# Transformer block: differential and sliding-window attention, then a convolutional feed-forward

A Trainium2 kernel in Tile, and a series of changes to it. Each change is traced through the code, then its result is given.

The kernel runs one transformer block on a 1024 by 1024 activation, with channels on partitions and tokens along the free axis. Float32 operands are split: `nc.scalar.copy` rounds a high `F32R` part, a subtraction leaves the low part, and TensorE accumulates products of the parts in PSUM. In attention, `da_step` and `sw_step` take tiles of scores from `psS`, add a distance bias and reduce on VectorE, exponentiate on ScalarE and transpose the result on TensorE; it is then multiplied by the value parts. The feed-forward down product in `down` is cut into seven block products named in `STAGES`, which accumulate into PSUM chains and are folded into `x3`. Tile derives the semaphores from tile accesses and hands out pool slots, while `issue_after` and `add_manual_dep` add chosen orderings.

## The inputs

The reference program's inputs, by name, type and shape:

~~~text
x: float32 [1, 1024, 1024]
norm_mix_w: float32 [1, 1024]
w_in: float32 [1, 1024, 4352]
lambda_q1: float32 [1, 64]
lambda_k1: float32 [1, 64]
lambda_q2: float32 [1, 64]
lambda_k2: float32 [1, 64]
subln_w: float32 [1, 128]
sinks: float32 [1, 8]
w_br_da: float32 [1, 512, 1024]
w_br_sw: float32 [1, 512, 1024]
w_mix_out: float32 [1, 1024, 1024]
norm_ffn_w: float32 [1, 1024]
w_up: float32 [1, 1024, 5632]
conv_w: float32 [1, 3, 5632]
conv_b: float32 [1, 5632]
w_down: float32 [1, 2816, 1024]
norm_final_w: float32 [1024]
~~~

## The kernel

This version passes the check below. Parts that the changes do not touch are left out, as marked.

~~~python
import math
from contextlib import ExitStack, nullcontext
import numpy as np
import concourse.bass as bass
import concourse.tile as tile
from concourse import mybir
from concourse.masks import make_identity
F32 = mybir.dt.float32
F32R = mybir.dt.float32r
AF = mybir.ActivationFunctionType
ALU = mybir.AluOpType
PSUM = bass.MemoryType.PSUM
DRAM = bass.MemoryType.DRAM
P = 128
D = 1024
T = 1024
KC = D // P
NB = T // P
H2 = 512
DFF = 2816
NF = DFF // P
EPS = 1e-6
RAW = 3
HP, HPB, HR = 7, 13, 11
STORE = (1, 6)
DEFER = (2, 4)
HK = NF // 2
CUTS = ((0, 6), (6, 11))
LPAD, RPAD = 480, 480
LAM_INIT = 0.2
STAGES = ("P1", "P2", "P5", "P6", "P3", "P7", "P4")
HALVES = ((2,), (0, 0, 0, 0, 1, 0, 1, 0), (0, 0, 0, 0, 1, 0, 1, 0), (0, 0, 0, 0, 1, 0, 1, 0), (0, 0, 0, 1, 1, 0, 1, 0), (1, 0, 1, 0, 1, 0, 1, 0), (0, 0, 1, 0, 1, 0, 1, 0), (4,))
NEGMASK = 1e30
C_NM, C_NF, C_NO, C_CB, C_CW, C_SUB, C_QS, C_SINK, C_LAM = 0, 8, 16, 24, 68, 200, 201, 205, 213
NVEC = C_LAM + 256
class Trunk:
    def __init__(self, tc, ins, out):
        self.tc, self.nc = tc, tc.nc
        (self.xT, self.w_in, self.w_br, self.w_mix, self.w_up, self.w_dn,
         self.vecs_d, self.bias_d) = ins
        self.out = out
        self.uid = 0
        self.stores = []
        self.uw = None
        self.front = None
        self.hs, self.defer, self.late = {}, [], []
    def name(self, s):
        self.uid += 1
        return f"{s}_{self.uid}"
    def tl(self, pool, shape, tag, dt=F32, **kw):
        return pool.tile(shape, dt, tag=tag, name=self.name(tag), **kw)
    def next_w(self, n=2):
        self.ahead(n)
        return self.wq.pop(0)
    def ahead(self, n):
        while len(self.wq) < n and self.wsrc and (self.wsrc[0][1] != "pair" or self.uw):
            src, nk, *eng = self.wsrc.pop(0)
            if nk == "pair":
                first, skip = eng or (False, 0)
                self.wq.append(self.split_pair(*self.sum_pair(src, first), skip))
            else:
                self.wq.append(self.load_w(src, nk, *eng))
        for i in range(min(2, len(self.wsrc)) if self.deep else 0):
            if len(self.wsrc[i]) == 2:
                self.wsrc[i] += None, None, self.load_raw(*self.wsrc[i])
    def sums_of(self):
        nc, d = self.nc, self.sd
        row = lambda m, r: self.w_dn[m].rearrange("p k c -> p (k c)")[:, r * HK * P:(r + 1) * HK * P]
        copy = lambda n, src: lambda m: nc.sync.dma_start(d[n][m], src(m))
        add = lambda n, o, r: lambda m: nc.gpsimd.dma_start(d[n][m], row(m + o, r), accum_op=ALU.add)
        for step in (copy("P5", lambda m: row(m + 4, 0)), copy("P7", lambda m: row(m + 4, 0)), add("P5", 4, 1), add("P7", 0, 0),
                     copy("P6", lambda m: d["P5"][m]), add("P6", 0, 0), copy("P3", lambda m: d["P6"][m]), add("P3", 0, 1)):
            for m in range(4):
                step(m)
                yield
    def sum_pair(self, src, first=False, idle=None):
        nc = self.nc
        g = self.tl(self.wp, [P, 2, 4, P], "raw", bufs=RAW)
        nc.sync.dma_start(g.rearrange("p a k c -> p (a k) c"), src[0])
        v = self.tl(self.wp, [P, 2, 4, P], "raw", bufs=RAW) if first and not idle else self.tl(self.uw, [P, 2, 4, P], idle or "rv", bufs=2)
        self.sync = nc.sync.dma_start(v.rearrange("p a k c -> p (a k) c"), src[1]).ins
        sa, sb = (self.tl(self.sfp[0], [P, 2, 4, P], self.sfp[1]) for _ in range(2))
        tt = nc.gpsimd.tensor_tensor
        tt(sa[:, 0], v[:, 0], v[:, 1], ALU.add)
        tt(sa[:, 1], sa[:, 0], g[:, 0], ALU.subtract)
        tt(sb[:, 0], g[:, 0], v[:, 0], ALU.subtract)
        self.sum = tt(sb[:, 1], g[:, 1], sa[:, 1], ALU.subtract).ins
        return g, v, sa, sb
    def split_pair(self, g, v, sa, sb, skip=0, end=4):
        nc = self.nc
        ops = {}
        for pool, h, l, src, names in ((self.wp, "wh", "wl", g, ("A11", "A12")), (self.uw, "sh", "sl", sa, ("S1", "S2")),
                                       (self.uw, "sh", "sl", sb, ("S3", "S4")), (self.wp, "wh", "wl", v[:, 1:2], ("A22",)))[skip:end]:
            n = len(names)
            hi = self.tl(pool, [P, n, 4, P], h, F32R)
            cast = nc.scalar.copy(hi, src)
            lo = self.tl(pool, [P, n, 4, P], l, F32R)
            low = nc.vector.tensor_tensor(lo, src, hi.bitcast(F32), ALU.subtract)
            if src is g:
                self.front = cast.ins, low.ins
            for i, name in enumerate(names):
                ops[name] = hi[:, i], lo[:, i]
        return ops
    def load_raw(self, src, nk):
        raw = self.tl(self.wp, [P, nk, P], "raw", bufs=RAW)
        self.nc.sync.dma_start(raw.rearrange("p (m k) c -> p m k c", m=src.shape[1]) if len(src.shape) == 4 else raw, src)
        return raw
    def load_w(self, src, nk=KC, eng=None, pool=None, raw=None):
        nc = self.nc
        if raw is None:
            raw = self.load_raw(src, nk)
        pool, h, l = pool or (self.wp, "wh", "wl")
        wh = self.tl(pool, [P, nk, P], h, F32R)
        self.hi = nc.scalar.copy(wh, raw)
        wl = self.tl(pool, [P, nk, P], l, F32R)
        self.lo = (eng or nc.vector).tensor_tensor(wl, raw, wh.bitcast(F32), ALU.subtract)
        return wh, wl
    def mm3_both(self, ps, w, act, kcs=range(KC), late=(), o=0):
        kcs = list(kcs)
        early = [k for k in kcs if k not in late]
        for ks in (early, list(late)):
            for hf in range(2):
                if ks:
                    self.mm3(ps[:, hf * H2:(hf + 1) * H2], w, act, hf, ks, ks[0] == kcs[0], ks[-1] == kcs[-1], o)
# ... lines 125 to 133 left out
    def col_sums(self, ps, sqs, n, c0):
        for b in range(n):
            for k, sq in enumerate(sqs):
                self.nc.tensor.matmul(ps[:, c0 + b:c0 + b + 1], sq[:, b * P:(b + 1) * P], self.ones,
                                      start=k == 0, stop=k == len(sqs) - 1)
    def rstd_cols(self, ssq_ps, n, width):
        nc = self.nc
        ms = self.tl(self.st, [P, 8], "ms")
        nc.vector.tensor_scalar(ms[:, :n], ssq_ps[:, :n], 1.0 / width, EPS, ALU.mult, ALU.add)
        rs = self.tl(self.st, [P, 8], "rs", bufs=2)
        self.pow = nc.gpsimd.tensor_tensor(rs[:, :n], ms[:, :n], self.mhalf[:, :n], ALU.pow)
        return rs
    def spread(self, ps, rs, b0, n=4):
        for b in range(n):
            self.nc.tensor.transpose(ps[:, b * P:(b + 1) * P], rs[:, b0 + b:b0 + b + 1].to_broadcast([P, P]), self.ident)
    def run(self):
        nc, tc = self.nc, self.tc
        with ExitStack() as ctx:
            for side, n in (("left", LPAD), ("right", RPAD)):
                pad = ctx.enter_context(tc.tile_pool(name=f"pad_{side}", bufs=1, side=side))
                pad.tile([P, n // 4], F32, name=f"pad_{side}_t")
            self.cp = ctx.enter_context(tc.tile_pool(name="cp", bufs=1))
            self.st = ctx.enter_context(tc.tile_pool(name="st", bufs=4))
            self.dp = ctx.enter_context(tc.tile_pool(name="dp", bufs=1, space=DRAM))
            self.ident = self.cp.tile([P, P], F32, name="ident")
            make_identity(nc, self.ident)
            self.ones = self.cp.tile([P, 1], F32, name="ones")
            nc.gpsimd.memset(self.ones, 1.0)
            self.mhalf = self.cp.tile([P, 8], F32, name="mhalf")
            nc.gpsimd.memset(self.mhalf, -0.5)
            self.vecs = self.cp.tile([P, NVEC], F32, name="vecs")
            warm = self.cp.tile([P, 1], F32, name="warm")
            nc.scalar.dma_start(self.vecs[:, C_NM:C_NM + KC], self.vecs_d[:, C_NM:C_NM + KC])
            self.warm = lambda: nc.scalar.activation(warm, self.ones, AF.Exp)
            self.rstd = self.cp.tile([P, T], F32, name="rstd")
            self.gd = self.dp.tile([16, P, T], F32, name="gd")
            self.x2d = self.dp.tile([8, P, T], F32, name="x2d")
            self.hd = self.dp.tile([NF, P, T], F32, name="hd")
            self.yd = self.dp.tile([8, P, T], F32, name="yd")
            self.sd = {n: self.dp.tile([4, P, HK * P], F32, name="sd" + n) for n in ("P5", "P6", "P3", "P7")}
            self.wp = ctx.enter_context(tc.tile_pool(name="wp", bufs=2))
            self.qd = self.dp.tile([18, 2, P, T], F32, name="qd")
            self.xctx = ExitStack()
            self.xp = self.xctx.enter_context(tc.tile_pool(name="xp", bufs=1, side="right", reuse_waits="tile"))
# ... lines 178 to 180 left out
            self.psS = self.pctx.enter_context(tc.tile_pool(name="psS", bufs=2, space=PSUM, reuse_waits="tile"))
            self.psT = self.pctx.enter_context(tc.tile_pool(name="psT", bufs=2, space=PSUM, reuse_waits="tile"))
            self.psG = self.pctx.enter_context(tc.tile_pool(name="psG", bufs=2, space=PSUM, reuse_waits="tile"))
            gctx = ExitStack()
            self.gpool = gctx.enter_context(tc.tile_pool(name="gp", bufs=2, reuse_waits="tile"))
# ... lines 186 to 211 left out
    def project(self):
        nc, tc = self.nc, self.tc
        self.xh = [self.xp.tile([P, T], F32R, name=f"xh{k}") for k in range(KC)]
        self.xl = [self.xp.tile([P, T], F32R, name=f"xl{k}") for k in range(KC)]
        self.xact = lambda kc, hf: (self.xh[kc][:, hf * H2:(hf + 1) * H2], self.xl[kc][:, hf * H2:(hf + 1) * H2])
        with ExitStack() as ctx:
            e = ctx.enter_context
            psA = self.psT = e(tc.tile_pool(name="psA", bufs=8, space=PSUM, reuse_waits="tile"))
            tx = e(tc.tile_pool(name="tx", bufs=1, side="right", reuse_waits="tile"))
            self.uw = e(tc.tile_pool(name="uwa", bufs=2, reuse_waits="tile"))
            self.sfp = e(tc.tile_pool(name="sfa", bufs=2, reuse_waits="tile")), "sf"
            ts = [[[tx.tile([P, T], F32R, name=f"t{n}{p}{k}") for p in "hl"] for n in ("13", "42")] for k in range(4)]
# ... lines 224 to 228 left out
            def blocks(n, kcs):
                wh, wl = ws[n]
                for kc in kcs:
                    for hf in range(2):
                        xh, xl = self.xact(kc, hf)
                        nc.tensor.matmul(ps[n][hf], wh[:, kc, :], xh, start=kc == 0, stop=False)
                        nc.tensor.matmul(ps[n][hf], wh[:, kc, :], xl, start=False, stop=False)
                        nc.tensor.matmul(ps[n][hf], wl[:, kc, :], xh, start=False, stop=kc == rows[-1])
            def diffs(k):
                (a, a2), (b, b2) = ([xr[r][:, hf * H2:(hf + 1) * H2] for hf in range(2)] for r in (k, k + 4))
                tt = nc.vector.tensor_tensor
                tt(a, a2, a, ALU.subtract)
                tt(a2, b2, a2, ALU.subtract)
                tt(b2, b2, a, ALU.subtract)
                tt(b, b2, b, ALU.subtract)
            def parts(k):
                for n, r in enumerate((k, k + 4)):
                    self.split(*ts[k][n], xr[r])
# ... lines 247 to 253 left out
            for _ in range(8):
                nc.tensor.matmul(ps[2][1], zero[:, :P], zero, start=True, stop=True)
            def fetch(n, k0, k1, eng=None):
                src, raw = (t[:, :, k0:k1] for t in w3[n][:2])
                (eng or nc.sync).dma_start(raw, src)
            def piece(n, k0, k1):
                raw, wh, wl = (t[:, :, k0:k1] for t in w3[n][1:])
                nc.scalar.copy(wh, raw)
                nc.vector.tensor_tensor(wl, raw, wh.bitcast(F32), ALU.subtract)
            with tc.tile_pool(name="xrp", bufs=6, reuse_waits="tile") as xrp:
                def fetch_x(kc, a=0, b=T):
                    if a == 0:
                        xr[kc] = self.tl(xrp, [P, T], "xr")
                    nc.sync.dma_start(xr[kc][:, a:b], self.xT[kc, :, a:b])
                def cut(kc, a=0, b=T):
                    x = xr[kc][:, a:b]
                    nc.scalar.mul(self.xh[kc][:, a:b], x, wcol(kc))
                    nc.vector.scalar_tensor_tensor(self.xl[kc][:, a:b], x, wcol(kc), self.xh[kc][:, a:b].bitcast(F32), ALU.mult, ALU.subtract)
                def load(kc):
                    fetch_x(kc)
                    cut(kc)
                    for n in range(3):
                        blocks(n, [kc])
                def square(kc):
                    x = xr[kc]
                    if kc == rows[0]:
                        nc.scalar.activation(acc, x, AF.Square)
                    else:
                        sq = self.tl(self.sfp[0], [P, T], "sf")
                        nc.scalar.activation(sq, x, AF.Square)
                        nc.vector.tensor_tensor(acc, acc, sq, ALU.add)
                def scale(k):
                    for kc in (k, k + 4):
                        nc.scalar.mul(xr[kc], xr[kc], wcol(kc))
# ... lines 288 to 354 left out
            tp = e(tc.tile_pool(name="tpa", bufs=1, reuse_waits="tile"))
# ... lines 356 to 382 left out
    def recombine(self, ps, us, tp, o):
# ... lines 384 to 394 left out
        tt(c21, u3, ps["P4"], ALU.subtract)
    def keep(self, m, u, to):
        nc = self.nc
        if self.kind[m] == "v":
# ... lines 399 to 410 left out
    def attention(self):
        nc, tc = self.nc, self.tc
        with ExitStack() as ctx:
            e = ctx.enter_context
            self.ap = e(tc.tile_pool(name="ap", bufs=1, side="right", reuse_waits="tile"))
            self.fpool = e(tc.tile_pool(name="fyp", bufs=1, side="right", reuse_waits="tile"))
            ap = self.ap
            lt = self.tl(self.gpool, [P, 64], "g", bufs=2)
            ls = self.st.tile([P, 4], F32, name="ls")
# ... lines 420 to 424 left out
            self.neglam = self.cp.tile([P, 1], F32, name="neglam")
            nc.vector.tensor_tensor(self.neglam, ls[:, 3:4], ls[:, 2:3], ALU.subtract)
            nc.vector.tensor_scalar(self.neglam, self.neglam, LAM_INIT, None, ALU.subtract)
            self.nsink = self.cp.tile([P, 8], F32, name="nsink")
            nc.vector.tensor_scalar(self.nsink, self.vecs[:, C_SINK:C_SINK + 8], -1.0, None, ALU.mult)
            self.subw = self.cp.tile([P, 1], F32, name="subw")
            nc.vector.tensor_scalar(self.subw, self.vecs[:, C_SUB:C_SUB + 1], 1.0 - LAM_INIT, None, ALU.mult)
            self.bias = ap.tile([P, T + 256], F32, name="bias")
# ... lines 433 to 466 left out
    def store(self, dst, src):
        self.stores.append((dst, src))
    def flush(self, keep):
        while len(self.stores) > keep:
            self.nc.scalar.dma_start(*self.stores.pop(0))
    def back_half(self, m, hf):
        if hf == 0:
            self.pw = self.next_w()
        ps = self.tl(self.psG, [P, H2], "g")
        self.mm3(ps, self.pw, self.xact, hf)
        g = self.tl(self.gpool, [P, H2], "g", bufs=2)
        self.nc.scalar.copy(g, ps)
        self.nc.scalar.dma_start(self.gd[m - 18, :, hf * H2:(hf + 1) * H2], g)
    def q_stacks(self, u):
        r = []
        for m in ((u,), (12, 13), (14, 15))[max(u - 3, 0)]:
            for c in range(2):
                a, b = slice(c * 64, c * 64 + 64), slice(64 - c * 64, 128 - c * 64)
                s = self.tl(self.ap, [P, T], "u", F32R, bufs=11)
                for part, to in enumerate((a, b)):
                    self.nc.sync.dma_start(s[to].bitcast(F32), self.qd[m, part, a])
                r.append(s)
        return r
    def k_stack(self, m, c):
        r = []
        for part in range(2):
            t = self.tl(self.ap, [P, T], "u", F32R, bufs=11)
            for to in range(2):
                self.nc.sync.dma_start(t[64 * to:64 * to + 64].bitcast(F32), self.qd[m, part, c * 64:c * 64 + 64])
            r.append(t)
        return r
    def kv_stacks(self, u):
        return [self.k_stack(4 + u, c) for c in range(2)] if u < 4 else self.k_stack(16, u - 4)
    def v32(self, m):
        v = self.tl(self.fpool, [P, T], "f", bufs=2)
        self.nc.sync.dma_start(v, self.qd[m, 0])
        return v
    def v_parts(self, u):
        nc = self.nc
        v32 = self.v32(8 + u)
        vh = self.tl(self.ap, [P, NB, P], "v", F32R, bufs=3)
        vl = self.tl(self.ap, [P, NB, P], "v", F32R, bufs=3)
        for b0 in (0, 4):
            ps = self.tl(self.psT, [P, 4, P], "t")
            for b in range(4):
                nc.tensor.transpose(ps[:, b, :], v32[:, (b0 + b) * P:(b0 + b + 1) * P], self.ident)
            nc.scalar.copy(vh[:, b0:b0 + 4, :], ps)
            nc.vector.tensor_tensor(vl[:, b0:b0 + 4, :], ps, vh[:, b0:b0 + 4, :].bitcast(F32), ALU.subtract)
        self.vhl = (vh, vl)
    def da_at(self, r):
        t = {}
        for g in range((2 * r + 2 + 3) // 4):
            for part in range(2):
                t[g, part] = self.tl(self.ap, [P, 4, 256], "aT", F32R, bufs=5)
        for part in range(2):
            j = 2 * r + 1
            self.nc.gpsimd.memset(t[j // 4, part][:, j % 4, 0:P].bitcast(F32), 0.0)
        return t
    def da_step(self, h, i, st, aT):
        nc, ap = self.nc, self.ap
        q, k = st
        slope = 4.0 ** -(h + 1)
        w = (i + 1) * P
        lo = P if w == 640 else 0
        cuts = ((0, 256),) if i == 0 else ((0, w),) if w <= H2 else ((0, H2 - lo), (H2 - lo, w))
        pr = []
        for c in range(2):
            sc = self.tl(self.psS, [P, T], "sc")
            qs = q[c][:, i * P:(i + 1) * P]
            for part in range(2):
                for n0, n1 in cuts:
                    nc.tensor.matmul(sc[:, lo + n0:lo + n1], qs, k[c][part][:, n0:n1], start=part == 0, stop=part == 1)
            L = self.tl(ap, [P, T], "L", bufs=4)
            s = self.tl(self.st, [P, 4], "sm", bufs=8)
            o = 896 - i * P
            nc.vector.tensor_tensor_reduce(L[:, :w], sc[:, lo:lo + w], self.bias[:, o:o + w], slope, 3e38, ALU.add, ALU.min, s[:, 0:1])
            nc.scalar.activation(L[:, :w], L[:, :w], AF.Exp, bias=s[:, 0:1], scale=-1.0, accum_out=s[:, 1:2] if c else self.s0[:, i:i + 1])
            pr.append(L)
        nc.vector.reciprocal(s[:, 2:3], s[:, 1:2])
        nc.vector.tensor_scalar(s[:, 3:4], self.s0[:, i:i + 1], s[:, 2:3], self.neglam, ALU.mult, ALU.mult)
        nc.vector.scalar_tensor_tensor(pr[0][:, :w], pr[1][:, :w], s[:, 3:4], pr[0][:, :w], ALU.mult, ALU.add)
        qo = (i % 2) * P
        for j0 in range(0, i + 1, 4):
            nj = min(4, i + 1 - j0)
            ps = self.tl(self.psT, [P, 4, P], "t")
            for j in range(nj):
                nc.tensor.transpose(ps[:, j, :], pr[0][:, (j0 + j) * P:(j0 + j + 1) * P], self.ident)
            hi, lo = aT[j0 // 4, 0], aT[j0 // 4, 1]
            nc.scalar.copy(hi[:, :nj, qo:qo + P], ps[:, :nj, :])
            nc.vector.tensor_tensor(lo[:, :nj, qo:qo + P], ps[:, :nj, :], hi[:, :nj, qo:qo + P].bitcast(F32), ALU.subtract)
    def da_av(self, h, r, aT, y):
# ... lines 558 to 567 left out
    def da_norm(self, h, y):
# ... lines 569 to 586 left out
        def half(hf):
            ps = self.tl(self.psT, [P, H2], "t")
            self.spread(ps, box[0], hf * 4)
            yy = y[:, hf * H2:(hf + 1) * H2]
            nc.vector.scalar_tensor_tensor(yy, yy, self.subw, ps, ALU.mult, ALU.mult)
            if hf == 1:
                self.store(self.yd[h], y)
        return [sums, lambda: half(0), lambda: half(1)]
    def sw_v(self, v32):
        nc = self.nc
        self.vsw = [self.tl(self.ap, [P, 4, 2, 2, 64], "v", F32R, bufs=3) for _ in range(2)]
        for n, t in enumerate(self.vsw):
            ps = self.tl(self.psT, [P, 4, 2, 64], "t")
            for b in range(4):
                nc.tensor.transpose(ps[:, b], v32[:, (4 * n + b) * P:(4 * n + b + 1) * P], self.ident)
            nc.scalar.copy(t[:, :, :, 0, :], ps)
            for g in range(2):
                nc.vector.tensor_tensor(t[:, :, g, 1, :], ps[:, :, g, :], t[:, :, g, 0, :].bitcast(F32), ALU.subtract)
    def sw_step(self, g, n, st):
        nc, ap = self.nc, self.ap
        q, k = st
        k0 = max(n - 1, 0) * P
        w = P if n == 0 else 256
        bo = T + (P if n == 0 else 0)
        sc = self.tl(self.psS, [P, 4, 256], "sc")
        s = self.tl(self.st, [P, 4, 4], "sw", bufs=4)
        L = self.tl(ap, [P, 4, 256], "L", bufs=4)
        for h in range(4):
            for part in range(2):
                nc.tensor.matmul(sc[:, h, :], q[h][:, n * P:(n + 1) * P], k[part][:, k0:k0 + 256], start=part == 0, stop=part == 1)
        a, at, we = (0, w, w + 1) if n == 0 else (1, 0, w)
        nc.gpsimd.tensor_copy(L[:, :, at:at + 1], self.nsink[:, 4 * g:4 * g + 4].unsqueeze(2))
        for h in range(4):
            slope, ns = 2.0 ** -(4 * g + h + 1), self.nsink[:, 4 * g + h:4 * g + h + 1]
            nc.vector.tensor_tensor_reduce(L[:, h, a:w], sc[:, h, a:w], self.bias[:, bo + a:bo + w], slope, ns, ALU.add, ALU.min, s[:, 0, h:h + 1])
        for h in range(4):
            nc.scalar.activation(L[:, h, :we], L[:, h, :we], AF.Exp, bias=s[:, 0, h:h + 1], scale=-1.0, accum_out=s[:, 2, h:h + 1])
        nc.vector.reciprocal(s[:, 3, :], s[:, 2, :])
        if n:
            nc.gpsimd.memset(L[:, :, 0:1], 0.0)
        for h in range(4):
            self.last = nc.vector.tensor_scalar(L[:, h, a:w], L[:, h, a:w], s[:, 3, h:h + 1], None, ALU.mult)
        po = self.tl(self.psT, [P, H2], "t")
        nblk = w // P
        parts = []
        for b in range(nblk):
            ps = self.tl(self.psT, [P, 4, P], "t")
            for h in range(4):
                nc.tensor.transpose(ps[:, h, :], L[:, h, b * P:(b + 1) * P], self.ident)
            pt = self.tl(ap, [P, 2, 4, P], "aT", F32R, bufs=5)
            hi, lo = pt[:, 0], pt[:, 1]
            nc.scalar.copy(hi, ps)
            nc.vector.tensor_tensor(lo, ps, hi.bitcast(F32), ALU.subtract)
            parts.append((hi, lo))
        for b, (hi, lo) in enumerate(parts):
            kb = k0 // P + b
            va = self.vsw[kb // 4][:, kb % 4, g]
            for m, pt in enumerate((hi, lo)):
                nc.tensor.matmul(po, va, pt, start=b == 0 and m == 0, stop=b == nblk - 1 and m == 1)
        t = self.tl(self.gpool, [P, 4, P], "g", bufs=2)[0:64]
        nc.scalar.copy(t, po[64:128].rearrange("p (h q) -> p h q", h=4))
        pv = po[0:64].rearrange("p (c e q) -> p c e q", c=2, e=2)
        tv = t.rearrange("p (c e) q -> p c e q", e=2)
        y = self.tl(ap, [P, 2, P], "ys", bufs=3)
        for e in range(2):
            nc.vector.tensor_tensor(y[64 * e:64 * e + 64], pv[:, :, e], tv[:, :, e], ALU.add)
        self.store(self.yd[4 + 2 * g:6 + 2 * g, :, n * P:(n + 1) * P].rearrange("c p q -> p c q"), y)
    def rest(self, gctx):
        nc, tc = self.nc, self.tc
        with ExitStack() as ctx:
# ... lines 657 to 659 left out
            with gctx, ExitStack() as bctx:
                yrp = bctx.enter_context(tc.tile_pool(name="yrp", bufs=4, reuse_waits="tile"))
                yp = bctx.enter_context(tc.tile_pool(name="yp", bufs=1, reuse_waits="tile"))
                bp = bctx.enter_context(tc.tile_pool(name="bp", bufs=2, reuse_waits="tile"))
                parts = []
                for c in range(8):
                    with tc.high_priority(200):
                        r = self.tl(yrp, [P, T], "yr")
                        nc.sync.dma_start(r, self.yd[c])
                    parts.append(self.split(*(yp.tile([P, T], F32R, name=f"y{p}{c}") for p in "hl"), r))
                    if self.back[7][0]:
# ... lines 671 to 673 left out
                mp = mctx.enter_context(tc.tile_pool(name="mp", bufs=1, side="right", reuse_waits="tile"))
                for m in range(KC):
                    w = self.next_w()
                    gs = []
                    for br in range(2):
# ... lines 679 to 681 left out
                        if m == 0:
                            tc.add_manual_dep(i.ins, self.last.ins.name, mybir.DependencyInfo(mybir.DependencyClass.Sync, mybir.DependencyReason.DATA),
                                              reason="softmax first")
                        with tc.issue_after(self.hi.ins) if br else nullcontext():
                            nc.scalar.activation(g, g, AF.Sigmoid)
                        gs.append(g)
                    ps = self.tl(self.psS, [P, T], "sc")
                    self.mm3_both(ps, w, yact[0], range(4))
                    nc.vector.tensor_tensor(gs[0], gs[0], ps, ALU.mult)
                    for hf in range(2):
# ... lines 692 to 694 left out
                        nc.vector.tensor_tensor(g, g, ps, ALU.mult)
                    (nc.vector if m == KC - 1 else nc.gpsimd).tensor_tensor(gs[0], gs[0], gs[1], ALU.add)
                    a = mp.tile([P, T], F32R, name=f"mh{m}")
                    b = mp.tile([P, T], F32R, name=f"ml{m}")
                    nc.scalar.copy(a, gs[0])
                    nc.vector.tensor_tensor(b, gs[0], a.bitcast(F32), ALU.subtract)
                    mh.append(a)
                    ml.append(b)
            pair = self.mix(mh, ml, mctx)
            self.hidden(pair)
            self.down()
    def split(self, hi, lo, src, eng=None):
        self.nc.scalar.copy(hi, src)
        self.lo = (eng or self.nc.vector).tensor_tensor(lo, src, hi.bitcast(F32), ALU.subtract)
        return hi, lo
    def mix(self, mh, ml, mctx):
        nc, tc = self.nc, self.tc
        self.fctx = ExitStack()
        self.cpl = self.fctx.enter_context(tc.tile_pool(name="cpl", bufs=2, reuse_waits="tile"))
        self.xctx2 = ExitStack()
        xc = self.xctx2.enter_context(tc.tile_pool(name="xc", bufs=1, reuse_waits="tile"))
        self.B = {}
        xt = {(n, k, p): xc.tile([P, w], F32R, name=f"{n}_{k}{p}") for n, w in (("B11", H2), ("B21", H2), ("T13", T), ("B22", H2)) for k in range(4) for p in "hl"}
        self.sfp = self.xctx2.enter_context(tc.tile_pool(name="sfp", bufs=2, reuse_waits="tile")), "sf"
        self.t42 = [self.tl(self.cpl, [P, T], "c") for _ in range(2)] + [self.tl(self.sfp[0], [P, T], "t42", bufs=1)]
        acc = self.rstd
        mact = lambda kc, hf: (mh[kc][:, hf * H2:(hf + 1) * H2], ml[kc][:, hf * H2:(hf + 1) * H2])
        self.tctx = ExitStack()
        xtp = self.tctx.enter_context(tc.tile_pool(name="xtp", bufs=2, reuse_waits="tile"))
        xw = {}
        for i, m in enumerate(self.mix_order):
            x2 = self.tl(xtp, [P, T], "x2")
            nc.sync.dma_start(x2, self.xT[m])
            w = self.next_w()
            ps = self.tl(self.psS, [P, T], "sc")
            self.mm3_both(ps, w, mact, late=(KC - 1,) if i == 0 else ())
            self.flush(0)
            nc.vector.tensor_tensor(x2, x2, ps, ALU.add)
            self.store(self.x2d[m], x2)
            xw[m] = self.tl(xtp, [P, T], "xw")
            nc.scalar.mul(xw[m], x2, self.vecs[:, C_NF + m:C_NF + m + 1])
            if i == 0:
                nc.scalar.activation(acc, x2, AF.Square)
            if i == 6:
                pair = self.sum_pair(self.wsrc.pop(0)[0], True)
            if i % 2:
                self.operands(xt, xtp, xw, i // 2)
            for hf in range(2 if i else 0):
                sq = self.tl(xtp, [P, H2], "t", bufs=3)
                nc.scalar.activation(sq, x2[:, hf * H2:(hf + 1) * H2], AF.Square)
                nc.gpsimd.tensor_tensor(acc[:, hf * H2:(hf + 1) * H2], acc[:, hf * H2:(hf + 1) * H2], sq, ALU.add)
        self.flush(0)
        mctx.close()
        self.pctx.close()
        return pair
# ... lines 750 to 752 left out
        def put(name, t):
            hi, lo = self.split(xt[name, k, "h"], xt[name, k, "l"], t)
            if name == "T13":
                self.B["T1", k], self.B["T3", k] = ((hi[:, c], lo[:, c]) for c in (slice(0, H2), slice(H2, T)))
            else:
                self.B[name, k] = hi, lo
# ... lines 759 to 778 left out
    def hidden(self, pair):
        nc, tc = self.nc, self.tc
        with ExitStack() as ctx:
            e = ctx.enter_context
            psF = e(tc.tile_pool(name="psF", bufs=8, space=PSUM, reuse_waits="tile"))
            self.psT = psF
            xc2 = e(tc.tile_pool(name="xc2", bufs=1, side="right", reuse_waits="tile"))
            self.uw = e(tc.tile_pool(name="uw", bufs=3, side="right", reuse_waits="tile"))
# ... lines 787 to 792 left out
            for j in range(NF):
                w, ps = ready.pop(j) if j else (w0, {})
                if j == 0:
# ... lines 796 to 798 left out
                    for k in range(4):
                        hi, lo = self.split(*(xc2.tile([P, T], F32R, name=f"T42_{k}{p}") for p in "hl"), self.t42[k])
                        self.B["T4", k], self.B["T2", k] = ((hi[:, c], lo[:, c]) for c in (slice(0, H2), slice(H2, T)))
                    self.tctx.close()
                    tp = e(tc.tile_pool(name="tp", bufs=2, side="right", reuse_waits="tile"))
# ... lines 804 to 862 left out
    def open_down(self):
        tc = self.tc
        self.dctx = ExitStack()
        self.hrp = self.dctx.enter_context(tc.tile_pool(name="hrp", bufs=HR, reuse_waits="tile"))
        self.hp = self.dctx.enter_context(tc.tile_pool(name="hp", bufs=HP, reuse_waits="tile"))
        self.nh, self.R = 0, {}
    def raw_h(self, j, hf, tag):
        r = self.tl(self.hrp, [P, H2], tag)
        self.load = self.nc.sync.dma_start(r, self.hd[j, :, hf * H2:(hf + 1) * H2])
        return r
    def parts_h(self, src):
        h = self.tl(self.hp if self.nh % (HP + HPB) < HP else self.hpb, [P, 2, H2], "h", F32R)
        self.nh += 1
        return self.split(h[:, 0], h[:, 1], src)
    def fetch_h(self, name, k):
        o, hf, tag = {"B11": (0, 0, "ha"), "B12": (0, 1, "hb"), "B22": (HK, 1, "hc"), "B21": (HK, 0, "hc")}[name]
        self.R[name, k] = self.raw_h(o + k, hf, tag)
# ... lines 880 to 906 left out
    def scaled(self, m, us, after=None):
        nc = self.nc
        nc.gpsimd.memset(us[:, 0:2], 0.0)
        i = (nc.vector if m % NF == 0 else nc.gpsimd).tensor_tensor(us[:, 2:], us[:, 2:], self.rstd, ALU.mult)
        if after is not None:
            self.tc.add_manual_dep(i.ins, after.ins.name, mybir.DependencyInfo(mybir.DependencyClass.Sync, mybir.DependencyReason.DATA), reason="later")
# ... lines 913 to 926 left out
    def down(self):
        nc, tc = self.nc, self.tc
        with ExitStack() as ctx:
            e = ctx.enter_context
            psD = self.psD = e(tc.tile_pool(name="psD", bufs=4, space=PSUM, reuse_waits="tile"))
            xp = e(tc.tile_pool(name="x3p", bufs=1, side="right", reuse_waits="tile"))
            self.hpb = e(tc.tile_pool(name="hpb", bufs=HPB, side="right", reuse_waits="tile"))
# ... lines 934 to 936 left out
            x3 = xp.tile([P, KC, T], F32, name="x3")
# ... lines 938 to 941 left out
            def fetch(name, *ks):
                for k in ks:
                    self.fetch_h(name, k)
            def prep(c):
                for _ in range(c):
                    if preps and preps[0] not in (("P4", k) for k, _ in again):
                        stage, k = preps.pop(0)
                        self.operand(stage, k)
                        if stage == "P7":
                            again.append((k, None))
            acc = []
            def norm(m, hf, a=0, b=H2):
                if not acc:
                    acc.extend(self.tl(self.cpl, [P, 2, H2], "c") for _ in range(2))
                x = x3[:, m, hf * H2 + a:hf * H2 + b]
                sum_ = acc[0][:, hf, a:b]
                sq = sum_ if m == 0 else acc[1][:, m % 2, a:b]
                nc.scalar.activation(sq, x, AF.Square)
                if m and (m < KC - 1 or hf):
                    tt(sum_, sum_, sq, ALU.add)
                nc.scalar.mul(x, x, self.vecs[:, C_NO + m:C_NO + m + 1])
                return sq
            def product(ps, w, stage, c, start, a=0, b=H2, each=None):
                k0, k1 = CUTS[c]
                for k in range(k0, k1):
                    h, l = (t[:, a:b] for t in self.B[stage, k])
                    for i, (v, x) in enumerate(((w[0], h), (w[0], l), (w[1], h))):
                        nc.tensor.matmul(ps, v[:, k - k0, :], x, start=start and k == i == 0, stop=k == HK - 1 and i == 2, skip_group_check=True)
                    if each:
                        each(k)
            def evict(ps, m, hf, done):
                x = col(m, hf)
                tt(x, x, ps, ALU.subtract if m > 3 else ALU.add)
                if done:
                    norm(m, hf)
            plan = {"P1": (1, True, 0, 0, False), "P2": (0, True, 0, 0, True), "P5": (0, True, 4, 1, False), "P6": (1, False, 0, 1, False),
                    "P3": (0, False, 0, 1, True), "P7": (1, False, 4, 1, True), "P4": (1, False, 4, 0, True)}
            loads = {0: [("B21", 0, 1, 2)], 1: [("B21", 3, 4, 5)], 4: [("B21", 6, 7)], 6: [("B21", 8, 9)], 7: [("B21", 10), ("B11", 0)]}
            for k in range(11):
                loads.setdefault(8 + k // 2, []).append(("B12", k))
                loads.setdefault(14 + k // 2, []).append(("B22", k))
            for k in range(1, 6):
                loads[7 + k].insert(0, ("B11", k))
            count = {0: 3, 1: 2, 3: 1, 4: 1, 6: 2, 7: 2}
            chains, owed, tail, i = [{}, {}], [], [], 0
            for stage in STAGES:
                which, start, o, hf, done = plan[stage]
                for c in range(2):
                    for m in range(4):
                        if stage == "P4" and c == 1 and m > 1:
                            break
                        with tc.high_priority(150 if i < 4 else 0), tc.issue_after(self.load.ins) if i == 1 else nullcontext():
                            w = self.next_w()
                        lo = self.lo
                        if start and c == 0:
                            chains[which][m] = bank(which)
                        ps = chains[which][m]
                        product(ps, w, stage, c, start)
                        if i % 8 == 2 and i < 32:
                            r, h = ((0, 0), (4, 1), (0, 1), (4, 0))[i // 8]
                            with tc.issue_after(self.load.ins):
                                nc.sync.dma_start(x3[:, r:r + 4, h * H2:(h + 1) * H2], self.x2d[r:r + 4, :, h * H2:(h + 1) * H2].rearrange("m p t -> p m t"))
                        for l in loads.get(i, ()):
                            fetch(*l)
                        for k, _ in again:
                            fetch("B21", k)
                        again.clear()
                        with tc.issue_after(self.hi.ins), tc.issue_after(lo.ins):
                            prep(count.get(i, 0) if i < 8 else 2 if i % 4 < 2 or i < 16 else 1)
                        if i in DEFER:
                            self.scaled(NF - 1, self.us[len(self.defer) % 2], lo)
                        if i - 1 in DEFER:
                            self.front = self.hi.ins, lo.ins
                            self.defer.pop(0)(lo)
                        if i in STORE:
                            with tc.issue_after(self.load.ins):
                                self.late.pop(0)()
                        for f in owed:
# ... lines 1020 to 1034 left out
                    def each(k, m=m):
                        if a and k == 9:
                            tail.pop(0)()
# ... lines 1038 to 1049 left out
                    def held(f):
                        with tc.issue_after(ev.ins):
                            f()
# ... lines 1053 to 1059 left out
    def last_norm(self, psD, sqs, x3, t0, a, b, pieces):
        nc = self.nc
        n, box = (b - a) // P, []
        def sums():
            ssq = self.tl(psD, [P, H2], "d")
            self.col_sums(ssq, sqs, n, 0)
            box.append(self.rstd_cols(ssq, n, D))
        def spread():
            ps = self.tl(psD, [P, H2], "d")
            self.spread(ps, box[0], 0, n)
            ps2 = self.tl(psD, [P, H2], "d")
            self.spread(ps2, box[0], 0, n)
            rs = self.rstd[:, t0 + a:t0 + b]
            nc.scalar.copy(rs, ps2[:, :b - a])
            box.extend((ps, rs))
        def scale(i):
            ps, rs = box[1:]
            for m0, m1, eng in pieces[i:i + 1]:
                x = x3[:, m0:m1, t0 + a:t0 + b]
                r = rs if eng is nc.gpsimd else ps[:, :b - a]
                eng.tensor_tensor(x, x, r.unsqueeze(1).to_broadcast([P, m1 - m0, b - a]), ALU.mult)
                (nc.scalar if i % 2 else nc.sync).dma_start(
                    self.out[m0:m1, :, t0 + a:t0 + b].rearrange("m p t -> p m t"), x)
        return [sums, spread] + [lambda i=i: scale(i) for i in range(len(pieces))]
def _chunks(w):
    k, n = w.shape
    return np.ascontiguousarray(w.reshape(k // P, P, n // P, P).transpose(2, 1, 0, 3))
def _cols(v):
    return np.ascontiguousarray(v.reshape(-1, P).T)
def _bias():
    p = np.arange(P, dtype=np.float32)[:, None]
    d = 896 + p - np.arange(T, dtype=np.float32)[None, :]
    da = np.where(d >= 0, d, np.float32(NEGMASK))
    d = 128 + p - np.arange(256, dtype=np.float32)[None, :]
    sw = np.where((d >= 0) & (d < 128), d, np.float32(NEGMASK))
    return np.concatenate([da, sw], 1).astype(np.float32)
def kernel(x, norm_mix_w, w_in, lambda_q1, lambda_k1, lambda_q2, lambda_k2, subln_w, sinks,
           w_br_da, w_br_sw, w_mix_out, norm_ffn_w, w_up, conv_w, conv_b, w_down, norm_final_w):
    import concourse.bacc as _bacc
    from concourse.bass_utils import run_bass_kernel_spmd as _run
    a = lambda t: np.asarray(t)
    rep = lambda v: np.broadcast_to(a(v).reshape(1, -1), (P, a(v).size))
    qs = np.empty((P, 4), np.float32)
    for h in range(8):
        qs[64 * (h % 2):64 * (h % 2) + 64, h // 2] = -0.125 * 2.0 ** (h + 1)
    cw = a(conv_w)[0].reshape(3, 2 * NF, P).transpose(2, 1, 0).reshape(P, -1)
    vecs = np.concatenate(
        [_cols(a(norm_mix_w)[0]), _cols(a(norm_ffn_w)[0]), _cols(a(norm_final_w)), _cols(a(conv_b)[0]), cw,
         a(subln_w)[0].reshape(P, 1), qs, rep(sinks), rep(lambda_q1), rep(lambda_k1), rep(lambda_q2), rep(lambda_k2)], 1)
    ins = {
        "xT": np.ascontiguousarray(a(x)[0].T).reshape(KC, P, T),
        "w_in": _chunks(a(w_in)[0]),
        "w_br": _chunks(np.concatenate([a(w_br_da)[0], a(w_br_sw)[0]], 0)),
        "w_mix": _chunks(a(w_mix_out)[0]),
        "w_up": _chunks(a(w_up)[0]),
# ... lines 1115 to 1120 left out
    for name, v in ins.items():
        arrays[f"in_{name}"] = v
        args.append(nc.dram_tensor(f"in_{name}", v.shape, mybir.dt.from_np(v.dtype), kind="ExternalInput").ap())
    out = nc.dram_tensor("out_T", (KC, P, T), F32, kind="ExternalOutput").ap()
    with tile.TileContext(nc) as tc:
        Trunk(tc, args, out).run()
    r = _run(nc, [arrays], core_ids=[0])
    got = np.asarray(r.results[0]["out_T"])
    return np.ascontiguousarray(got.reshape(D, T).T).reshape(1, T, D)
~~~

## The check

Each version is built for the chip and then run in the instruction-level simulator with its race detector on. The run must end, and the outputs must be finite and agree with the reference within bounds. A version can fail by a data race (a PSUM bank conflict among them), a semaphore race, a deadlock, NaN or inf, wrong values, a read of memory that it has not written, or a refusal by the build. The simulator fills memory that was never written with NaN and refuses most reads of bytes that still belong to an earlier tile. Tile gives a tile its slot at its first write; tiles of one tag take their slots in the order in which the code first writes them, while other ready work may be reordered; a deadlock over slots is found when the kernel is built.

## Change 1, to the kernel above

~~~diff
--- before.py
+++ after.py
@@ -33,6 +33,8 @@
 NEGMASK = 1e30
 C_NM, C_NF, C_NO, C_CB, C_CW, C_SUB, C_QS, C_SINK, C_LAM = 0, 8, 16, 24, 68, 200, 201, 205, 213
 NVEC = C_LAM + 256
+TERMS = ((0, 0), (1, 0), (0, 1))
+HEADS = (0, 2, 1, 3)
 class Trunk:
     def __init__(self, tc, ins, out):
         self.tc, self.nc = tc, tc.nc
@@ -478,14 +480,15 @@
         self.nc.scalar.copy(g, ps)
         self.nc.scalar.dma_start(self.gd[m - 18, :, hf * H2:(hf + 1) * H2], g)
     def q_stacks(self, u):
+        return [self.parts_of(m) for m in ((u,), (12, 13), (14, 15))[max(u - 3, 0)]]
+    def parts_of(self, m):
         r = []
-        for m in ((u,), (12, 13), (14, 15))[max(u - 3, 0)]:
+        for part in range(2):
+            t = self.tl(self.ap, [P, T], "u", F32R, bufs=11)
             for c in range(2):
-                a, b = slice(c * 64, c * 64 + 64), slice(64 - c * 64, 128 - c * 64)
-                s = self.tl(self.ap, [P, T], "u", F32R, bufs=11)
-                for part, to in enumerate((a, b)):
-                    self.nc.sync.dma_start(s[to].bitcast(F32), self.qd[m, part, a])
-                r.append(s)
+                a = slice(64 * c, 64 * c + 64)
+                self.nc.sync.dma_start(t[a].bitcast(F32), self.qd[m, part, a])
+            r.append(t)
         return r
     def k_stack(self, m, c):
         r = []
@@ -496,7 +499,7 @@
             r.append(t)
         return r
     def kv_stacks(self, u):
-        return [self.k_stack(4 + u, c) for c in range(2)] if u < 4 else self.k_stack(16, u - 4)
+        return self.parts_of(4 + u) if u < 4 else self.k_stack(16, u - 4)
     def v32(self, m):
         v = self.tl(self.fpool, [P, T], "f", bufs=2)
         self.nc.sync.dma_start(v, self.qd[m, 0])
@@ -530,12 +533,13 @@
         lo = P if w == 640 else 0
         cuts = ((0, 256),) if i == 0 else ((0, w),) if w <= H2 else ((0, H2 - lo), (H2 - lo, w))
         pr = []
-        for c in range(2):
-            sc = self.tl(self.psS, [P, T], "sc")
-            qs = q[c][:, i * P:(i + 1) * P]
-            for part in range(2):
-                for n0, n1 in cuts:
-                    nc.tensor.matmul(sc[:, lo + n0:lo + n1], qs, k[c][part][:, n0:n1], start=part == 0, stop=part == 1)
+        scs = [self.tl(self.psS, [P, T], "sc") for _ in range(2)]
+        for n0, n1 in cuts:
+            for n, (qp, kp) in enumerate(TERMS):
+                for c, sc in enumerate(scs):
+                    r = slice(64 * c, 64 * c + 64)
+                    nc.tensor.matmul(sc[:, lo + n0:lo + n1], q[0][qp][r, i * P:(i + 1) * P], k[kp][r, n0:n1], start=n == 0, stop=n == 2)
+        for c, sc in enumerate(scs):
             L = self.tl(ap, [P, T], "L", bufs=4)
             s = self.tl(self.st, [P, 4], "sm", bufs=8)
             o = 896 - i * P
@@ -611,13 +615,15 @@
         sc = self.tl(self.psS, [P, 4, 256], "sc")
         s = self.tl(self.st, [P, 4, 4], "sw", bufs=4)
         L = self.tl(ap, [P, 4, 256], "L", bufs=4)
-        for h in range(4):
-            for part in range(2):
-                nc.tensor.matmul(sc[:, h, :], q[h][:, n * P:(n + 1) * P], k[part][:, k0:k0 + 256], start=part == 0, stop=part == 1)
+        for c in range(2):
+            for i, (qp, kp) in enumerate(TERMS):
+                for e in range(2):
+                    r = slice(64 * e, 64 * e + 64)
+                    nc.tensor.matmul(sc[:, 2 * e + c, :], q[c][qp][r, n * P:(n + 1) * P], k[kp][r, k0:k0 + 256], start=i == 0, stop=i == 2)
         a, at, we = (0, w, w + 1) if n == 0 else (1, 0, w)
         nc.gpsimd.tensor_copy(L[:, :, at:at + 1], self.nsink[:, 4 * g:4 * g + 4].unsqueeze(2))
         for h in range(4):
-            slope, ns = 2.0 ** -(4 * g + h + 1), self.nsink[:, 4 * g + h:4 * g + h + 1]
+            slope, ns = 2.0 ** -(4 * g + HEADS[h] + 1), self.nsink[:, 4 * g + h:4 * g + h + 1]
             nc.vector.tensor_tensor_reduce(L[:, h, a:w], sc[:, h, a:w], self.bias[:, bo + a:bo + w], slope, ns, ALU.add, ALU.min, s[:, 0, h:h + 1])
         for h in range(4):
             nc.scalar.activation(L[:, h, :we], L[:, h, :we], AF.Exp, bias=s[:, 0, h:h + 1], scale=-1.0, accum_out=s[:, 2, h:h + 1])
@@ -645,8 +651,8 @@
                 nc.tensor.matmul(po, va, pt, start=b == 0 and m == 0, stop=b == nblk - 1 and m == 1)
         t = self.tl(self.gpool, [P, 4, P], "g", bufs=2)[0:64]
         nc.scalar.copy(t, po[64:128].rearrange("p (h q) -> p h q", h=4))
-        pv = po[0:64].rearrange("p (c e q) -> p c e q", c=2, e=2)
-        tv = t.rearrange("p (c e) q -> p c e q", e=2)
+        pv = po[0:64].rearrange("p (e c q) -> p c e q", c=2, e=2)
+        tv = t.rearrange("p (e c) q -> p c e q", e=2)
         y = self.tl(ap, [P, 2, P], "ys", bufs=3)
         for e in range(2):
             nc.vector.tensor_tensor(y[64 * e:64 * e + 64], pv[:, :, e], tv[:, :, e], ALU.add)
~~~

The change replaces the stacked 128-row score products by three 64-row products per score map over separate high and low parts, and reorders the sliding-window heads within `sc`. Two things are to be checked: whether slope, `self.nsink` column and output place all belong to the head held in each slot of `sc`, and whether no `start` flag clears an unfinished sum in the same PSUM bank.

`sw_step` now fills `sc[:, 2 * e + c, :]` from half `e` of chunk `c`. The replaced `q_stacks` listed its stacks by chunk and then by half, so that half is head 2c+e of the group. Slots 0 to 3 therefore hold heads 0, 2, 1, 3, which is `HEADS`. The slope reads `HEADS[h]`, and `(e c q)` returns slot 2e+c to half `e` of chunk `c`.

The sink does not follow. `self.nsink` is `vecs` negated, in the host order of `rep(sinks)`, so column 4g+1 belongs to head 4g+1 while slot 1 holds head 4g+2; slot 2 has the reverse. A wrong `ns` alone would only shift the exponent. The column copied into `L[:, :, at:at + 1]` is summed into `s[:, 2]`, whose reciprocal scales the row.

The `start` flags do no harm. A slot is 1 KiB, so for one `c` the two open sums are slot `c` in the first bank and slot 2+c in the second, and all three terms finish before `c` advances. Heads 1, 2, 5 and 6 are thus normalised with another head's sink, and the output is wrong.

Verdict: it gives wrong values.

Result: the version gave wrong values.

~~~text
output 0 (1, 1024, 1024): relative error 4.881e-02 (under 2e-2 is asked for); farthest at (0, 2, 605): 1.616416096687317 for -12.703222274780273
~~~

## Change 2, to the kernel above

~~~diff
--- before.py
+++ after.py
@@ -33,6 +33,8 @@
 NEGMASK = 1e30
 C_NM, C_NF, C_NO, C_CB, C_CW, C_SUB, C_QS, C_SINK, C_LAM = 0, 8, 16, 24, 68, 200, 201, 205, 213
 NVEC = C_LAM + 256
+TERMS = ((0, 0), (1, 0), (0, 1))
+HEADS = (0, 2, 1, 3)
 class Trunk:
     def __init__(self, tc, ins, out):
         self.tc, self.nc = tc, tc.nc
@@ -478,14 +480,15 @@
         self.nc.scalar.copy(g, ps)
         self.nc.scalar.dma_start(self.gd[m - 18, :, hf * H2:(hf + 1) * H2], g)
     def q_stacks(self, u):
+        return [self.parts_of(m) for m in ((u,), (12, 13), (14, 15))[max(u - 3, 0)]]
+    def parts_of(self, m):
         r = []
-        for m in ((u,), (12, 13), (14, 15))[max(u - 3, 0)]:
+        for part in range(2):
+            t = self.tl(self.ap, [P, T], "u", F32R, bufs=11)
             for c in range(2):
-                a, b = slice(c * 64, c * 64 + 64), slice(64 - c * 64, 128 - c * 64)
-                s = self.tl(self.ap, [P, T], "u", F32R, bufs=11)
-                for part, to in enumerate((a, b)):
-                    self.nc.sync.dma_start(s[to].bitcast(F32), self.qd[m, part, a])
-                r.append(s)
+                a = slice(64 * c, 64 * c + 64)
+                self.nc.sync.dma_start(t[a].bitcast(F32), self.qd[m, part, a])
+            r.append(t)
         return r
     def k_stack(self, m, c):
         r = []
@@ -496,7 +499,7 @@
             r.append(t)
         return r
     def kv_stacks(self, u):
-        return [self.k_stack(4 + u, c) for c in range(2)] if u < 4 else self.k_stack(16, u - 4)
+        return self.parts_of(4 + u) if u < 4 else self.k_stack(16, u - 4)
     def v32(self, m):
         v = self.tl(self.fpool, [P, T], "f", bufs=2)
         self.nc.sync.dma_start(v, self.qd[m, 0])
@@ -530,12 +533,13 @@
         lo = P if w == 640 else 0
         cuts = ((0, 256),) if i == 0 else ((0, w),) if w <= H2 else ((0, H2 - lo), (H2 - lo, w))
         pr = []
-        for c in range(2):
-            sc = self.tl(self.psS, [P, T], "sc")
-            qs = q[c][:, i * P:(i + 1) * P]
-            for part in range(2):
-                for n0, n1 in cuts:
-                    nc.tensor.matmul(sc[:, lo + n0:lo + n1], qs, k[c][part][:, n0:n1], start=part == 0, stop=part == 1)
+        scs = [self.tl(self.psS, [P, T], "sc") for _ in range(2)]
+        for n0, n1 in cuts:
+            for n, (qp, kp) in enumerate(TERMS):
+                for c, sc in enumerate(scs):
+                    r = slice(64 * c, 64 * c + 64)
+                    nc.tensor.matmul(sc[:, lo + n0:lo + n1], q[0][qp][r, i * P:(i + 1) * P], k[kp][r, n0:n1], start=n == 0, stop=n == 2)
+        for c, sc in enumerate(scs):
             L = self.tl(ap, [P, T], "L", bufs=4)
             s = self.tl(self.st, [P, 4], "sm", bufs=8)
             o = 896 - i * P
@@ -611,13 +615,15 @@
         sc = self.tl(self.psS, [P, 4, 256], "sc")
         s = self.tl(self.st, [P, 4, 4], "sw", bufs=4)
         L = self.tl(ap, [P, 4, 256], "L", bufs=4)
-        for h in range(4):
-            for part in range(2):
-                nc.tensor.matmul(sc[:, h, :], q[h][:, n * P:(n + 1) * P], k[part][:, k0:k0 + 256], start=part == 0, stop=part == 1)
+        for c in range(2):
+            for i, (qp, kp) in enumerate(TERMS):
+                for e in range(2):
+                    r = slice(64 * e, 64 * e + 64)
+                    nc.tensor.matmul(sc[:, 2 * e + c, :], q[c][qp][r, n * P:(n + 1) * P], k[kp][r, k0:k0 + 256], start=i == 0, stop=i == 2)
         a, at, we = (0, w, w + 1) if n == 0 else (1, 0, w)
         nc.gpsimd.tensor_copy(L[:, :, at:at + 1], self.nsink[:, 4 * g:4 * g + 4].unsqueeze(2))
         for h in range(4):
-            slope, ns = 2.0 ** -(4 * g + h + 1), self.nsink[:, 4 * g + h:4 * g + h + 1]
+            slope, ns = 2.0 ** -(4 * g + HEADS[h] + 1), self.nsink[:, 4 * g + h:4 * g + h + 1]
             nc.vector.tensor_tensor_reduce(L[:, h, a:w], sc[:, h, a:w], self.bias[:, bo + a:bo + w], slope, ns, ALU.add, ALU.min, s[:, 0, h:h + 1])
         for h in range(4):
             nc.scalar.activation(L[:, h, :we], L[:, h, :we], AF.Exp, bias=s[:, 0, h:h + 1], scale=-1.0, accum_out=s[:, 2, h:h + 1])
@@ -645,8 +651,8 @@
                 nc.tensor.matmul(po, va, pt, start=b == 0 and m == 0, stop=b == nblk - 1 and m == 1)
         t = self.tl(self.gpool, [P, 4, P], "g", bufs=2)[0:64]
         nc.scalar.copy(t, po[64:128].rearrange("p (h q) -> p h q", h=4))
-        pv = po[0:64].rearrange("p (c e q) -> p c e q", c=2, e=2)
-        tv = t.rearrange("p (c e) q -> p c e q", e=2)
+        pv = po[0:64].rearrange("p (e c q) -> p c e q", c=2, e=2)
+        tv = t.rearrange("p (e c) q -> p c e q", e=2)
         y = self.tl(ap, [P, 2, P], "ys", bufs=3)
         for e in range(2):
             nc.vector.tensor_tensor(y[64 * e:64 * e + 64], pv[:, :, e], tv[:, :, e], ALU.add)
@@ -1105,7 +1111,7 @@
     cw = a(conv_w)[0].reshape(3, 2 * NF, P).transpose(2, 1, 0).reshape(P, -1)
     vecs = np.concatenate(
         [_cols(a(norm_mix_w)[0]), _cols(a(norm_ffn_w)[0]), _cols(a(norm_final_w)), _cols(a(conv_b)[0]), cw,
-         a(subln_w)[0].reshape(P, 1), qs, rep(sinks), rep(lambda_q1), rep(lambda_k1), rep(lambda_q2), rep(lambda_k2)], 1)
+         a(subln_w)[0].reshape(P, 1), qs, rep(a(sinks).reshape(2, 2, 2).transpose(0, 2, 1)), rep(lambda_q1), rep(lambda_k1), rep(lambda_q2), rep(lambda_k2)], 1)
     ins = {
         "xT": np.ascontiguousarray(a(x)[0].T).reshape(KC, P, T),
         "w_in": _chunks(a(w_in)[0]),
~~~

The change computes attention scores as three 64-row products per score map from separate high and low parts, reorders the sliding-window heads in `sc`, and permutes the sinks on the host. Two things are to be checked: whether sums interleaved in `psS` tiles keep their partial results across `start` flags, and whether the permuted `self.nsink`, `HEADS` and the `po` unpacking name the same head for each slot.

In `da_step` the two halves write separate `psS` tiles of two banks each, and every cut lies in one bank; at `w == 640` the cuts are columns 128 to 512 and 512 to 768. In `sw_step` a slot is 256 fp32 values, so slots 0 and 1 share a bank and slots 2 and 3 the next. For one `c` the open sums are slots `c` and 2+c. The Trainium skill's page "PSUM — Partial Sum Buffer" says a first matmul clears the written-bits of its whole bank, but not the data. Only one sum is open per bank at a time, and the slot finished under `c` = 0 keeps its data. Within a step's score products, rows 0 to 63 and rows 64 to 127 also write different banks.

Slot 2e+c holds half `e` of chunk `c`, which is head 2c+e, so the slots hold heads 0, 2, 1, 3 as `HEADS` lists. The host's `reshape(2, 2, 2).transpose(0, 2, 1)` puts sink 4g+2c+e in column 4g+2e+c. The `(e c q)` pattern sends slot 2e+c to `y[64 * e:64 * e + 64]`, chunk `c`. Slope, sink and output place name one head.

Verdict: it passes the check.

Result: the version passed the check.

## Change 3, on top of change 2

~~~diff
--- before.py
+++ after.py
@@ -623,7 +623,7 @@
         a, at, we = (0, w, w + 1) if n == 0 else (1, 0, w)
         nc.gpsimd.tensor_copy(L[:, :, at:at + 1], self.nsink[:, 4 * g:4 * g + 4].unsqueeze(2))
         for h in range(4):
-            slope, ns = 2.0 ** -(4 * g + HEADS[h] + 1), self.nsink[:, 4 * g + h:4 * g + h + 1]
+            slope, ns = 2.0 ** -(4 * g + h + 1), self.nsink[:, 4 * g + h:4 * g + h + 1]
             nc.vector.tensor_tensor_reduce(L[:, h, a:w], sc[:, h, a:w], self.bias[:, bo + a:bo + w], slope, ns, ALU.add, ALU.min, s[:, 0, h:h + 1])
         for h in range(4):
             nc.scalar.activation(L[:, h, :we], L[:, h, :we], AF.Exp, bias=s[:, 0, h:h + 1], scale=-1.0, accum_out=s[:, 2, h:h + 1])
~~~

The change derives the sliding-window slope in `sw_step` from the slot index `h` instead of `HEADS[h]`. Two things are to be checked: whether the slope applied to `sc[:, h, :]` matches the head whose `qs`-scaled query filled that slot, and whether the `self.nsink` column and the `(e c q)` unpacking of `po` assign that same head to the slot.

The matmul loops write `sc[:, 2 * e + c, :]` from rows `64 * e` of `q[c]`. The host sets `qs` at rows `64 * (h % 2)` and column `h // 2` to `-0.125 * 2.0 ** (h + 1)`, so half `e` of chunk `c` is head 2c+e of its group. Slot 1 holds head 4g+2, and its query carries 2^(4g+3). The changed line gives slot 1 the slope 2^-(4g+2), twice what that head needs. Slot 2 holds head 4g+1 and gets 2^-(4g+3), half of what it needs. Slots 0 and 3 agree with their index.

`tensor_tensor_reduce` adds `self.bias` to the scores and scales the sum, so both the scores and the distance penalty are doubled in slot 1 and halved in slot 2. The exponential of such logits is a different distribution and not a shifted one.

Nothing downstream cancels this. The host's transposed sinks put the sink of head 4g+2 in column 4g+1, unscaled, and `(e c q)` returns slot 1 to half 0 of chunk 1. Heads 1, 2, 5 and 6 reach `yd` with wrong attention weights, so the output values are wrong.

Verdict: it gives wrong values.

Result: the version gave wrong values.

~~~text
output 0 (1, 1024, 1024): relative error 1.021e-01 (under 2e-2 is asked for); farthest at (0, 6, 995): 0.8540604710578918 for 7.936953067779541
~~~
